# AdaLN-modulated block: two gated FFNs around an mLSTM and recurrent mixer

A Trainium2 kernel in Tile, and a series of changes to it. Each change is traced through the code, then its result is given.

The kernel runs `ffn`, `mixer` and `ffn` again over 256 rows of width 2048, with a residual and normalisation step in `boundary` after each. Weights arrive by DMA in 2048-column tiles of tag `raw` (4 slots); most are split into a high and a low F32R part and multiplied in three products that accumulate in 8 PSUM banks of tag `ps`. The modulation columns `adac` come from 144 `ada_tile` calls, each a DMA and one `tensor_tensor_reduce`; `tick` spreads them among the weight loads at a rate held in `credit`, and `ada_until` issues the rest where they are needed. `gated` leaves its two products in `u` tiles, and `later` holds the `turn` that writes them into `hth` and `htl` until two more `tile_done` calls have been traced (each `mov_w` makes one). Tile derives waits from the traced accesses, while `Pinned` engines and `issue_after` add order inside `boundary` and for the delayed turns.

## The inputs

The reference program's inputs, by name, type and shape:

~~~text
x: float32 [1, 256, 2048]
c: float32 [1, 2048]
w_ada: float32 [1, 2048, 18432]
b_ada: float32 [1, 18432]
ffn1_w13: float32 [1, 2048, 11264]
ffn1_w2: float32 [1, 5632, 2048]
w_in: float32 [1, 2048, 6152]
b_in: float32 [1, 6152]
mlstm_norm_g: float32 [1, 4, 256]
rg_conv_w: float32 [1, 4, 1024]
rg_conv_b: float32 [1, 1024]
rg_wa: float32 [1, 8, 128, 128]
rg_ba: float32 [1, 1024]
rg_wx: float32 [1, 8, 128, 128]
rg_bx: float32 [1, 1024]
rg_lambda: float32 [1, 1024]
w_out: float32 [1, 2048, 2048]
ffn2_w13: float32 [1, 2048, 11264]
ffn2_w2: float32 [1, 5632, 2048]
ln_g: float32 [1, 3, 2048]
ln_b: float32 [1, 3, 2048]
~~~

## The kernel

This version passes the check below. Parts that the changes do not touch are left out, as marked.

~~~python
from contextlib import ExitStack, contextmanager
from itertools import chain
import numpy as np
import concourse.bass as bass
import concourse.tile as tile
from concourse import mybir
from concourse._compat import with_exitstack
from concourse.masks import make_identity
F32 = mybir.dt.float32
F32R = mybir.dt.float32r
AF = mybir.ActivationFunctionType
ALU = mybir.AluOpType
P = 128
D = 2048
S = 256
KT = D // P
NT = S // P
DFF = 5632
NFF = DFF // P
H = 4
DH = 256
CW = 4
RG_C = 8.0
ALPHA = float(2.0 ** 0.25)
EPS = 1e-5
GRP = 8
STAGES = (2, 4, 5, 5)
RAMP = 32
EARLY = (0, 1, 2)
RAMP_RATE = (1.0, 0.63, 0.6, 0.6)
FFN1_RATE = 0.68
MIX_RATE = 0.76
FFN2_RATE = 0.3
MOD_ACT = (3, 2)
SLOT = 2176
AFF = 1536
NORM_DVE = 1024
@with_exitstack
def block_kernel(ctx: ExitStack, tc: tile.TileContext, a: dict, out: bass.AP):
    nc = tc.nc
    cst = ctx.enter_context(tc.tile_pool(name="cst", bufs=1))
    big = ctx.enter_context(tc.tile_pool(name="big", bufs=1))
    wp = ctx.enter_context(tc.tile_pool(name="wp", bufs=1))
    psp = ctx.enter_context(tc.tile_pool(name="psp", bufs=8, space=bass.MemoryType.PSUM))
    sm = ctx.enter_context(tc.tile_pool(name="sm", bufs=4))
    ph = ctx.enter_context(tc.tile_pool(name="ph", bufs=1))
    dram = ctx.enter_context(tc.tile_pool(name="dram", bufs=1, space=bass.MemoryType.DRAM))
    def slot(name, dtype=F32):
        return ph.tile([P, SLOT], dtype, tag="slot", bufs=6, name=name)
    def spare():
        return [slot(w, F32R)[:, 0:2048] for w in ("sh", "sl")]
    def bank(name):
        return psp.tile([P, 512], F32, tag="ps", name=name)
    def raw_tile(name):
        return wp.tile([P, 2048], F32, tag="raw", bufs=4, name=name)
    credit = [0.0, 0.0]
    fine = [False]
    def load(src, name, into=None):
        tick()
        raw = raw_tile("r" + name)
        nc.sync.dma_start(raw, src)
        return raw, name, into
    def split(tile, act, low):
        raw, name, into = tile
        hi, lo = into() if into else [wp.tile([P, 2048], F32R, tag=w, bufs=3, name=w[0] + name) for w in ("hi", "lo")]
        step = 512 if fine[0] else 2048
        cols = [slice(c, c + step) for c in range(0, 2048, step)]
        for w in cols:
            act.copy(cut(hi, w), like(raw[:, w], hi))
        for w in cols:
            low.tensor_sub(cut(lo, w), like(raw[:, w], lo), cut(hi, w).bitcast(F32))
        return hi, lo
    def load_w(src, name, into=None):
        return split(load(src, name, into), nc.scalar, nc.vector)
    def cut(t, w):
        return t[:, w] if len(t.shape) == 2 else t[:, w.start // P:w.stop // P, :]
    def like(ap, t):
        return ap if len(t.shape) == 2 else ap.rearrange("p (a b) -> p a b", b=P)
    class Pinned:
        def __init__(self, engine):
            self.engine = engine
            self.last = None
        def __getattr__(self, op):
            def issue(*args, **kw):
                self.last = getattr(self.engine, op)(*args, **kw)
                tc.keep_in_program_order(self.last)
                return self.last
            return issue
    V, A, G, T = (Pinned(e) for e in (nc.vector, nc.scalar, nc.gpsimd, nc.tensor))
    @contextmanager
    def behind():
        with ExitStack() as stack:
            for e in (V, A, G):
                stack.enter_context(tc.issue_after(e.last.ins))
            yield
    ident = cst.tile([P, P], F32, name="ident")
    make_identity(nc, ident)
    mhalf = cst.tile([P, 1], F32, name="mhalf")
    nc.gpsimd.memset(mhalf, -0.5)
    def rows_of(ps, col):
        for k in range(4):
            nc.tensor.transpose(ps[:, k * P:(k + 1) * P], col[:, k:k + 1].to_broadcast([P, P]), ident)
    scb = big.tile([P, D], F32, name="scb")
    sc = cst.tile([P, KT], F32, name="sc")
    nc.scalar.dma_start(sc, a["c"])
    nc.scalar.activation(sc, sc, AF.Silu)
    for n in range(4):
        ps = bank(f"pc{n}")
        rows_of(ps, sc[:, 4 * n:4 * n + 4])
        nc.scalar.copy(scb[:, n * 512:(n + 1) * 512], ps)
    x = big.tile([P, NT, D], F32, name="x")
    u2 = big.tile([P, KT, 2, S], F32R, name="u2")
    uh, ul = u2[:, :, 0, :], u2[:, :, 1, :]
    badac = cst.tile([P, 3, 3, KT], F32, name="badac")
    adac = cst.tile([P, 3, 3, KT], F32, name="adac")
    modc = adac[:, :, 0:2, :]
    gate = big.tile([P, D], F32, name="gate")
    todo = list(enumerate(_ada_tiles()))
    def ada_tile():
        i, (s, j, kt) = todo.pop(0)
        raw = raw_tile(f"ada{i}")
        nc.sync.dma_start(raw, a["w_ada"][i])
        nc.vector.tensor_tensor_reduce(raw, raw, scb, 1.0, badac[:, s, j, kt:kt + 1], ALU.mult, ALU.add,
                                       adac[:, s, j, kt:kt + 1])
    def ada_until(s, j, kt):
        while any(key == (s, j, kt) for _, key in todo):
            ada_tile()
    def tick():
        credit[0] += credit[1]
        while todo and credit[0] >= 1.0:
            credit[0] -= 1.0
            ada_tile()
    def gate_rows(s, weight):
        pt = bank(f"adag{s}")
        nc.tensor.transpose(pt[0:KT, 0:P], adac[:, s, 2, :], ident)
        row = sm.tile([KT, P], F32, tag="grow", bufs=1, name=f"grow{s}")
        nc.scalar.mul(row, pt[0:KT, 0:P], weight)
        line = dram.tile([1, D], F32, name=f"line{s}")
        nc.gpsimd.dma_start(line.rearrange("o (k p) -> (o k) p", p=P), row)
        nc.gpsimd.dma_start(gate, line.to_broadcast([P, D]))
    def rstd_of(var, name):
        v = sm.tile([P, 1], F32, tag="ve", name="ve" + name)
        nc.gpsimd.tensor_scalar_add(v, var, EPS)
        r = sm.tile([P, 1], F32, tag="rs", name="rs" + name)
        nc.gpsimd.tensor_tensor(r, v, mhalf, op=ALU.pow)
        return r
    def stats_of(src, name):
        st = sm.tile([P, 4, 6], F32, tag="st", name="st" + name)
        for n in range(4):
            nc.vector.bn_stats(st[:, n, :], src[:, n * 512:(n + 1) * 512])
        return st
    def aggr(st, name):
        mv = sm.tile([P, 2], F32, tag="mv", name="mv" + name)
        nc.vector.bn_aggr(mv, st.rearrange("p a b -> p (a b)"))
        return mv, rstd_of(mv[:, 1:2], name)
    def moments(st, nm):
        mv, r = aggr(st, nm)
        b = sm.tile([P, 1], F32, tag="nb", name="nb" + nm)
        nc.scalar.mul(b, mv[:, 0:1], -1.0)
        nc.scalar.activation(b, b, AF.Copy, scale=r)
        return mv, r, b
    def normed(st, t, n, nm, on_vector=0):
        mv, r, b = moments(st, nm)
        for k in range(0, D, 512):
            c = slice(k, k + 512)
            if k < on_vector:
                nc.vector.tensor_scalar(n[:, c], x[:, t, c], mv[:, 0:1], r, op0=ALU.subtract, op1=ALU.mult)
            else:
                nc.scalar.activation(n[:, c], x[:, t, c], AF.Identity, bias=b, scale=r)
    def modulate(s, ns, k0, k):
        for kt in range(k0, k0 + k, 2):
            w = min(2, k0 + k - kt)
            ps = bank(f"tu{s}_{kt}")
            for j in range(w):
                for t in range(NT):
                    nc.tensor.transpose(ps[:, j * S + t * P:j * S + (t + 1) * P],
                                        ns[t][:, (kt + j) * P:(kt + j + 1) * P], ident)
            u = sm.tile([P, 2, S], F32, tag="u", bufs=2, name=f"u{s}_{kt}")
            for j in range(w):
# ... lines 180 to 184 left out
    def ln_rows(s):
        gb = []
        for w in ("ln_g", "ln_b"):
            r = raw_tile(f"{w}{s}")
            nc.sync.dma_start(r, a[w][s:s + 1, :].to_broadcast([P, D]))
            gb.append(r)
        return gb
    def stat_w(ps, hl, w0=0, k0=0, k=KT, first=True, last=True):
        hi, lo = hl
        for j in range(k):
            w = slice(w0 + j * P, w0 + (j + 1) * P)
            st = first and j == 0
            sp = last and j == k - 1
            nc.tensor.matmul(ps, hi[:, w], uh[:, k0 + j, :], start=st, stop=False)
            nc.tensor.matmul(ps, hi[:, w], ul[:, k0 + j, :], start=False, stop=False)
            nc.tensor.matmul(ps, lo[:, w], uh[:, k0 + j, :], start=False, stop=sp)
    def stat_u(ps, hl):
        hi, lo = hl
        for k in range(KT):
            w = slice(k * P, (k + 1) * P)
            nc.tensor.matmul(ps, hi[:, w], u2[:, k].rearrange("p w b -> p (w b)"), start=k == 0, stop=False)
            nc.tensor.matmul(ps[:, 0:S], lo[:, w], uh[:, k, :], start=False, stop=k == KT - 1)
    def mov_t(ps, hl, acth, actl, k0, t, first, last):
        hi, lo = hl
        tk = slice(t * P, (t + 1) * P)
        for j in range(4):
            w = slice(j * 512, (j + 1) * 512)
            o = like(ps, hi)
            nc.tensor.matmul(o, acth[:, k0 + j, tk], cut(hi, w), start=first and j == 0, stop=False)
            nc.tensor.matmul(o, acth[:, k0 + j, tk], cut(lo, w), start=False, stop=False)
            mm = nc.tensor.matmul(o, actl[:, k0 + j, tk], cut(hi, w), start=False, stop=last and j == 3)
        return mm
    pend = []
    def later(tiles, work):
        pend.append([tiles, work])
    def tile_done(mm):
        for p in pend:
            p[0] -= 1
        while pend and pend[0][0] <= 0:
            with tc.issue_after(mm.ins):
                pend.pop(0)[1]()
    def flush():
        while pend:
            pend.pop(0)[1]()
    def mov_w(pss, hl, acth, actl, k0, first, last):
        for t in range(NT):
            mm = mov_t(pss[t], hl, acth, actl, k0, t, first, last)
        tile_done(mm)
    def half(t):
        return lambda: [u[:, :, t * P:(t + 1) * P] for u in (uh, ul)]
    def rows(k):
        return lambda: [u2[:, i:i + 4].rearrange("p a w b -> p (a w b)") for i in (k, k + 4)]
    def residual(s, t, n, y, sts):
        c = slice(n * 512, (n + 1) * 512)
        g = sm.tile([P, 512], F32, tag="gy", bufs=2, name=f"gy{s}{t}{n}")
        nc.vector.tensor_mul(g, y, gate[:, c])
        (nc.gpsimd if sts else nc.vector).tensor_add(x[:, t, c], x[:, t, c], g)
        if sts:
            nc.vector.bn_stats(sts[t][:, n, :], x[:, t, c])
    def scale_x():
        for t in range(NT):
            A.mul(x[:, t, :], x[:, t, :], ALPHA)
    def rstd_in_order(var, nm, sign=1.0):
        v = sm.tile([P, 1], F32, tag="ve", name="ve" + nm)
        G.tensor_scalar(v, var, sign, EPS, op0=ALU.mult, op1=ALU.add)
        r = sm.tile([P, 1], F32, tag="rs", name="rs" + nm)
        G.tensor_tensor(r, v, mhalf, op=ALU.pow)
        return r
    def boundary(s, ps, hls, order, mm, sts, following):
# ... lines 254 to 259 left out
        if following:
            late = [k for k in range(4) if k not in ready]
            fw.update((k, load(tiles[k], f"{nm}{k}")) for k in late)
            sbt = sm.tile([P, 2], F32, tag="sb", bufs=1, name=f"sb{s}")
            sb, sbs = sbt[:, 0:1], sbt[:, 1:2]
        def products(t):
            for n in order[t]:
                if (t, n) not in ps:
                    ps[t, n] = bank(f"tl{s}{t}{n}")
                mm(ps[t, n], t, n)
        def take(t, n):
            gy = sm.tile([P, 512], F32, tag="gy", bufs=2, name=f"gy{s}{t}{n}")
            V.tensor_mul(gy, ps[t, n], gate[:, cs[n]])
            yield
            V.tensor_add(x[:, t, cs[n]], x[:, t, cs[n]], gy)
            yield
            V.bn_stats(sts[t][:, n, :], x[:, t, cs[n]])
            yield
        def norm(t):
            mv = sm.tile([P, 2], F32, tag="mv", name=f"mvp{s}{t}")
            V.bn_aggr(mv, sts[t].rearrange("p a b -> p (a b)"))
            r = rstd_in_order(mv[:, 1:2], f"p{s}{t}")
            sq = sm.tile([P, 2, 4], F32, tag="sq", bufs=2, name=f"sq{s}{t}")
            for c in cs:
                V.scalar_tensor_tensor(x[:, t, c], x[:, t, c], mv[:, 0:1], g[:, c], op0=ALU.subtract, op1=ALU.mult)
                yield
            for n, c in enumerate(cs):
                if following:
                    V.scalar_tensor_tensor(x[:, t, c], x[:, t, c], r, b[:, c], op0=ALU.mult, op1=ALU.add,
                                           accum_out=sq[:, 0, n:n + 1])
                    junk = sm.tile([P, 512], F32, tag="u", bufs=2, name=f"junk{s}{t}{n}")
                    A.activation(junk, x[:, t, c], AF.Square, bias=sbs, scale=D ** -0.5,
                                 accum_out=sq[:, 1, n:n + 1])
                else:
                    V.scalar_tensor_tensor(x[:, t, c], x[:, t, c], r, b[:, c], op0=ALU.mult, op1=ALU.add)
                    nc.sync.dma_start(out[t * P:(t + 1) * P, c], x[:, t, c])
                yield
            if following:
                tot = sm.tile([P, 4], F32, tag="tot", bufs=2, name=f"tot{s}{t}")
                V.tensor_reduce(tot[:, 0:2], sq, op=ALU.add, axis=mybir.AxisListType.X)
                V.tensor_scalar(tot[:, 2:3], tot[:, 0:1], 1.0 / D, sb, op0=ALU.mult, op1=ALU.add)
                V.scalar_tensor_tensor(tot[:, 3:4], tot[:, 2:3], tot[:, 2:3], tot[:, 1:2], op0=ALU.mult,
                                       op1=ALU.subtract)
                r = rstd_in_order(tot[:, 3:4], f"n{s}{t}", -1.0)
                nm_ = sm.tile([P, 2], F32, tag="nb", name=f"nbn{s}{t}")
                A.activation(nm_[:, 0:1], tot[:, 2:3], AF.Identity, bias=sb, scale=-1.0)
                A.activation(nm_[:, 1:2], nm_[:, 0:1], AF.Copy, scale=r)
                mrb[t] = nm_[:, 0:1], r, nm_[:, 1:2]
                yield
        def n_of(t, n, k):
            m, r, nb = mrb[t]
            if k == 0:
                V.tensor_scalar(n[:, cs[k]], x[:, t, cs[k]], m, r, op0=ALU.add, op1=ALU.mult)
            else:
                A.activation(n[:, cs[k]], x[:, t, cs[k]], AF.Identity, bias=nb, scale=r)
        def turned(t, n, k):
            pt = bank(f"tu{s}{t}_{k}")
            for j in range(4):
                T.transpose(pt[:, j * P:(j + 1) * P], n[:, (4 * k + j) * P:(4 * k + j + 1) * P], ident)
            return pt
        def u_of(t, pt, k, u=None):
            whole = u is not None
            if not whole:
                u = sm.tile([P, 4, P], F32, tag="u", bufs=2, name=f"u{s}{t}_{k}")
            for j in range(4):
                h, m = (modc[:, s + 1, i, 4 * k + j:4 * k + j + 1] for i in range(2))
                A.activation(u[:, j, :], pt[:, j * P:(j + 1) * P], AF.Identity, bias=h, scale=m)
            if not whole:
                split_u(t, u, k)
        def split_u(t, u, k):
            tk = slice(t * P, (t + 1) * P)
            A.copy(uh[:, 4 * k:4 * k + 4, tk], u)
            V.tensor_sub(ul[:, 4 * k:4 * k + 4, tk], u, uh[:, 4 * k:4 * k + 4, tk].bitcast(F32))
        def whole_t(ps, raw, u, last):
            for j in range(4):
                nc.tensor.matmul(ps, u[:, j, :], raw[:, cs[j]], start=False, stop=last and j == 3)
        def takes(t, ns):
            for n in ns:
                yield from take(t, n)
        def run(steps, m=100):
            for _ in range(m):
                if next(steps, steps) is steps:
                    return
# ... lines 343 to 373 left out
        def first(k):
            if k in late:
                whole_t(ps0, fw[k][0], un[k], k == 3)
            else:
                mov_t(ps0, fw[k], uh, ul, k * 4, 0, k == 0, k == 3)
# ... lines 379 to 410 left out
    def new_stats(s):
        return [sm.tile([P, 4, 6], F32, tag="sts", bufs=2, name=f"sts{s}{t}") for t in range(NT)]
    def ffn(s, w13, w2, start, following=None):
# ... lines 414 to 419 left out
        def new_h(gi):
            hts[gi] = [slot(f"{w}{gi}", F32R)[:, 0:GRP * S].rearrange("p (a b) -> p a b", a=GRP) for w in ("hth", "htl")]
        def rows_block(b, pg=None):
            i = 8 * (b - b0)
            if pg is None:
                pg = [bank(f"fg{s}{b}{t}") for t in range(NT)]
                for k in range(4):
                    mov_w(pg, load_w(w13[i + k], f"fg{s}_{b}{k}"), uh, ul, k * 4, k == 0, k == 3)
            pv = [bank(f"fv{s}{b}{t}") for t in range(NT)]
            for k in range(4):
                mov_w(pv, load_w(w13[i + 4 + k], f"fv{s}_{b}{k}"), uh, ul, k * 4, k == 0, k == 3)
            if 4 * b // GRP not in hts:
                new_h(4 * b // GRP)
            gated(b, pg, pv)
        def gated(b, g, v, fresh=None):
            sg = []
            for t in range(NT):
                w = sm.tile([P, 512], F32, tag="u", bufs=2, name=f"sg{s}{b}{t}")
                nc.scalar.activation(w, g[t], AF.Silu)
                nc.vector.tensor_mul(w, w, v[t])
                sg.append(w)
            later(2, lambda: turn(b, sg, fresh))
        def turn(b, sg, fresh=None):
# ... lines 443 to 446 left out
            for t in range(NT):
# ... lines 448 to 452 left out
                nc.scalar.copy(hth[:, i:i + 4, tk], ps)
                nc.vector.tensor_sub(htl[:, i:i + 4, tk], ps, hth[:, i:i + 4, tk].bitcast(F32))
        units = RAMP // 2
        blocks = RAMP // 4
        room, sgs = {}, {}
        def rooms():
            extra = [slot(f"extra{i}")[:, 0:D] for i in range(2)]
            homes = [None, extra[0], extra[1], yacc[0], gate, yacc[1], x[:, 0, :], x[:, 1, :]]
            for b in range(1, blocks):
                q4 = [homes[b][:, 512 * i:512 * (i + 1)] for i in range(4)]
                room[2 * b], room[2 * b + 1] = q4[0:2], q4[2:4]
        def ramp(ns):
# ... lines 465 to 468 left out
            for st, k in enumerate(STAGES):
                credit[:] = 0.0, RAMP_RATE[st]
                first, last = st == 0, st == len(STAGES) - 1
                if last:
# ... lines 473 to 475 left out
                def tile_of(i):
                    nonlocal n_w
                    if i not in hls:
                        hls[i] = load_w(a["w13_r"][n_w], f"ra{n_w}")
                        n_w += 1
                    return hls[i]
                def banks(q):
                    if q < 2:
                        if first:
                            kept[q] = [bank(f"kp{q}{t}") for t in range(NT)]
                        return kept[q]
                    return [bank(f"rp{st}_{q}{t}") for t in range(NT)]
                def products(q, pss, j0, nj):
                    a0, a1 = j0 == 0, j0 + nj == k
# ... lines 490 to 493 left out
                    for t in range(NT):
                        tk = slice(t * P, (t + 1) * P)
                        for j in range(j0, j0 + nj):
                            hi, lo = tile_of((q * k + j) // 4)
                            w = slice((q * k + j) % 4 * 512, (q * k + j) % 4 * 512 + 512)
                            nc.tensor.matmul(pss[t], uh[:, k0 + j, tk], hi[:, w], start=a0 and j == j0, stop=False)
                            nc.tensor.matmul(pss[t], uh[:, k0 + j, tk], lo[:, w], start=False, stop=False)
                            mm = nc.tensor.matmul(pss[t], ul[:, k0 + j, tk], hi[:, w], start=False,
                                                  stop=a1 and j == j0 + nj - 1)
                    return mm
                if first:
                    ada_until(0, 1, 0)
                    fine[0] = True
                    tile_of(0)
                    fine[0] = False
                    modulate(0, ns, 0, 1)
                    for q in EARLY:
# ... lines 511 to 559 left out
                    rows_block(b)
        def fetch():
            with tc.issue_after(evac[-1].ins):
                nc.scalar.dma_start(bq, a["b_s"])
                nc.scalar.dma_start(rgp, a["rgp"])
            for t in range(NT):
                nc.scalar.dma_start(x[:, t, :], a["x"][t * P:(t + 1) * P, :])
            scale_x()
        def g2(gi):
            grp = groups[gi]
            hth, htl = hts[gi]
            nk = len(grp) // 4
            for n in range(4):
                c = slice(n * 512, (n + 1) * 512)
                pss = [bank(f"py{gi}_{n}_{t}") for t in range(NT)]
                for k in range(nk):
                    kg = grp[0] // 4 + k
                    mov_w(pss, load_w(w2[kg * 4 + n], f"w2{s}_{kg}_{n}"), hth, htl, k * 4,
                          k == 0, k == nk - 1)
                for t in range(NT):
                    if gi == 0:
                        evac.append(nc.scalar.copy(yacc[t][:, c], pss[t]))
                    else:
                        nc.vector.tensor_add(yacc[t][:, c], yacc[t][:, c], pss[t])
        ps_last = {}
        def g2_kept(gi):
            hth, htl = hts[gi]
            for n in range(4):
                for t in range(NT):
                    ps_last[t, n] = bank(f"tl{s}{t}{n}")
                for k in range(2):
                    hl = load_w(w2[(2 * gi + k) * 4 + n], f"w2{s}_{2 * gi + k}_{n}")
                    mov_w([ps_last[t, n] for t in range(NT)], hl, hth, htl, k * 4, k == 0, False)
        done = 0
        if start is not None:
            ramp(start)
            credit[:] = 0.0, FFN1_RATE
            done = 2
            g2(0)
            flush()
        else:
            pg = nxt.pop()
            credit[:] = -2.0, FFN2_RATE
            rows_block(0, pg)
        for gi in range(done, len(groups)):
            g1(gi)
            if gi == 2 and not start:
                scale_x()
            if gi == len(groups) - 2:
                ada_until(s, 2, KT - 1)
                gate_rows(s, 0.5)
            if gi == len(groups) - 1:
                g2_kept(gi - 1)
            elif gi:
                g2(gi - 1)
                if gi == len(groups) - 2:
                    for t in range(NT):
                        for n in range(4):
                            residual(s, t, n, yacc[t][:, n * 512:(n + 1) * 512], None)
        if following:
            ada_until(s + 1, 1, KT - 1)
        hth, htl = hts[len(groups) - 1]
        credit[:] = 0.0, 0.0
        fine[0] = True
        hls = [load_w(w2[(NFF // 4 - 1) * 4 + n], f"w2{s}l{n}", (spare, half(0), half(1), None)[n]) for n in range(4)]
        boundary(s, ps_last, hls, ((0, 1, 2, 3), (3, 0, 1, 2)),
                 lambda ps, t, n: mov_t(ps, hls[n], hth, htl, 0, t, False, True), sts, following)
    def log1p_exp_neg(dst, src, z, q):
        nc.vector.scalar_tensor_tensor(z, src, -1.0, src, op0=ALU.mult, op1=ALU.max)
        nc.scalar.activation(z, z, AF.Exp, scale=-1.0)
        nc.vector.tensor_scalar_add(q, z, 2.0)
        nc.vector.reciprocal(q, q)
        nc.vector.tensor_mul(z, z, q)
        nc.vector.tensor_mul(q, z, z)
        nc.vector.tensor_scalar_mul(dst, q, 1.0 / 17)
        for k in (15, 13, 11, 9, 7, 5, 3):
            nc.vector.scalar_tensor_tensor(dst, dst, 1.0 / k, q, op0=ALU.add, op1=ALU.mult)
        nc.vector.scalar_tensor_tensor(dst, dst, 1.0, z, op0=ALU.add, op1=ALU.mult)
        nc.vector.tensor_scalar_mul(dst, dst, 2.0)
    bq = cst.tile([P, 33], F32, name="bq")
    rgp = cst.tile([P, 8, 8], F32, name="rgp")
    spt = cst.tile([P, 5, 8], F32, name="spt")
    sp8, nsp8 = spt[:, 0, :], spt[:, 1, :]
    def softplus_lambda():
        lam = rgp[:, 7, :]
        log1p_exp_neg(sp8, lam, spt[:, 2, :], spt[:, 3, :])
        nc.vector.tensor_scalar(spt[:, 4, :], lam, -1.0, 0.0, op0=ALU.mult, op1=ALU.max)
        nc.vector.tensor_add(sp8, sp8, spt[:, 4, :])
        nc.vector.tensor_scalar_mul(sp8, sp8, RG_C)
        nc.vector.tensor_scalar_mul(nsp8, sp8, -1.0)
    def mixer(following):
        s = 1
        def v8(tile):
            return tile[:, 0:8 * S].rearrange("p (a b) -> p a b", a=8)
        def causal():
            nc.gpsimd.memset(msk, 0.0)
            nc.gpsimd.affine_select(out=msk, in_=msk, compare_op=ALU.is_ge, fill=-1e30, base=0,
                                    pattern=[[1, S]], channel_multiplier=-1)
        def proj(i0, n, dst, after=None):
            for i in range(n):
                ps = bank(f"pj{i0 + i}")
                stat_u(ps, load_w(a["w_s"][i0 + i], f"s{i0 + i}"))
                nc.scalar.activation(dst[:, i, -S:], ps[:, 0:S], AF.Identity, bias=bq[:, i0 + i:i0 + i + 1])
                nc.vector.tensor_add(dst[:, i, -S:], dst[:, i, -S:], ps[:, S:])
                if after and i in after:
                    after[i]()
        def brow(src, c, name):
            r = sm.tile([P, 512], F32, tag="gy", bufs=2, name=name)
            nc.scalar.dma_start(r, src[:, c].to_broadcast([P, 512]))
            return r
        for n in range(2):
            c = slice(n * 512, (n + 1) * 512)
            w = [a["w_vo"][8 + n * 4 + k] for k in range(4)]
            if n == 0:
                pss = nxt.pop()
                credit[:] = -2.0, MIX_RATE
                og = slot("og")[:, 0:2048].rearrange("p (t d) -> p t d", t=NT)
            else:
                pss = [bank(f"po{n}{t}") for t in range(NT)]
                for k in range(4):
                    mov_w(pss, load_w(w[k], f"o{n}{k}"), uh, ul, k * 4, k == 0, k == 3)
            with behind():
                bias = brow(a["b_vo"], slice(1024 + n * 512, 1024 + (n + 1) * 512), f"bo{n}")
# ... lines 683 to 687 left out
        ggt = slot("gg")
        pif = bank("pif")
        stat_w(pif[:, :S], load_w(a["w_s"][0], "if"))
        ig, fg, lf, z4, q4 = [ggt[0:4, i * S:(i + 1) * S] for i in range(5)]
# ... lines 692 to 696 left out
        gs, mt = misc[0:4, 768:768 + S], misc[0:4, 1792:1792 + S]
        nc.gpsimd.memset(ones, 1.0)
        gcol = sm.tile([P, 64], F32, tag="gcol", bufs=1, name="gcol")[:, 0:8]
        emc = sm.tile([P, 8], F32, tag="emc", bufs=1, name="emc")
        def gates():
            nc.scalar.activation(ig, pif[0:4, :S], AF.Identity, bias=bq[0:4, 0:1])
            nc.scalar.activation(fg, pif[32:36, :S], AF.Identity, bias=bq[32:36, 0:1])
            log1p_exp_neg(lf, fg, z4, q4)
            nc.vector.scalar_tensor_tensor(lf, fg, 0.0, lf, op0=ALU.min, op1=ALU.subtract)
            nc.vector.tensor_tensor_scan(fc, ones, lf, 0.0, op0=ALU.mult, op1=ALU.add)
            nc.vector.tensor_sub(gs, ig, fc)
            nc.vector.tensor_tensor_scan(mx, ones, gs, 0.0, op0=ALU.mult, op1=ALU.max)
            nc.vector.tensor_scalar_mul(nmx, mx, -1.0)
            nc.vector.tensor_add(mt, fc, mx)
        def gate_cols():
            pcol = bank("pcol")
            for t in range(NT):
                T.transpose(pcol[:, t * 4:t * 4 + 4], gs[:, t * P:(t + 1) * P], ident[0:4, 0:4])
                T.transpose(pcol[:, 8 + t * 4:12 + t * 4], mt[:, t * P:(t + 1) * P], ident[0:4, 0:4])
            nc.vector.tensor_copy(gcol, pcol[:, 0:8])
            nc.scalar.activation(emc, pcol[:, 8:16], AF.Exp, scale=-1.0)
# ... lines 718 to 721 left out
        def conv():
            for n in range(8):
                nc.vector.tensor_scalar(xc[:, n, :], xr[:, n, 0:S], rgp[:, 0, n:n + 1], rgp[:, 4, n:n + 1],
                                        op0=ALU.mult, op1=ALU.add)
                for tap in range(1, CW):
                    nc.vector.scalar_tensor_tensor(xc[:, n, :], xr[:, n, tap:tap + S], rgp[:, tap, n:n + 1],
                                                   xc[:, n, :], op0=ALU.mult, op1=ALU.add)
        def rg_gates():
            wax = raw_tile("wax").rearrange("p (a b) -> p a b", a=16)
            nc.sync.dma_start(wax, a["wax"])
            for n in range(8):
                pr = bank(f"pr{n}")
                nc.tensor.matmul(pr[:, 0:S], wax[:, n, :], xc[:, n, :], start=True, stop=True)
                nc.tensor.matmul(pr[:, S:], wax[:, 8 + n, :], xc[:, n, :], start=True, stop=True)
                nc.scalar.activation(rr[:, n, :], pr[:, 0:S], AF.Sigmoid, bias=rgp[:, 5, n:n + 1])
                nc.scalar.activation(ii[:, n, :], pr[:, S:], AF.Sigmoid, bias=rgp[:, 6, n:n + 1])
        def recurrence():
            for n in range(0, 8, 2):
# ... lines 740 to 744 left out
                sq = sm.tile([P, 2, S], F32, tag="u", bufs=2, name=f"sq{n}")
# ... lines 746 to 748 left out
            nc.vector.tensor_mul(ii, ii, xc)
            nc.gpsimd.memset(rr[:, :, 0:1], 0.0)
            nc.vector.tensor_tensor_scan(hr.rearrange("p a b -> p (a b)"), rr.rearrange("p a b -> p (a b)"),
                                         ii.rearrange("p a b -> p (a b)"), 0.0, op0=ALU.mult, op1=ALU.add)
        def rg_out():
            for n in range(0, 8, 2):
                b = slice(n, n + 2)
                t2 = sm.tile([P, 2, S], F32, tag="u", bufs=2, name=f"t2{n}")
                nc.vector.tensor_mul(t2, gg[:, b, :], gg[:, b, :])
                nc.vector.tensor_scalar(t2, t2, 0.044715, 1.0, op0=ALU.mult, op1=ALU.add)
                nc.vector.tensor_mul(t2, t2, gg[:, b, :])
                nc.scalar.activation(t2, t2, AF.Tanh, scale=float(np.sqrt(2.0 / np.pi)))
                nc.vector.scalar_tensor_tensor(t2, t2, 1.0, gg[:, b, :], op0=ALU.add, op1=ALU.mult)
                nc.vector.scalar_tensor_tensor(t2, t2, 0.5, hr[:, b, :], op0=ALU.mult, op1=ALU.mult)
                nc.scalar.copy(rh[:, b, :], t2)
                nc.vector.tensor_sub(rl[:, b, :], t2, rh[:, b, :].bitcast(F32))
        nc.gpsimd.memset(xr[:, :, 0:3], 0.0)
        proj(1, 8, xr, {1: gates})
        scale_x()
# ... lines 768 to 771 left out
        rg_out()
        ada_until(1, 2, KT - 1)
        gate_rows(1, 1.0)
        v = slot("v")[:, 0:NT * H * (DH + 1)].rearrange("p (t h d) -> p t h d", t=NT, h=H)
        for n in range(2):
            pss = [bank(f"pv{n}{t}") for t in range(NT)]
            bias = brow(a["b_vo"], slice(n * 512, (n + 1) * 512), f"bv{n}")
            for k in range(4):
                mov_w(pss, load_w(a["w_vo"][n * 4 + k], f"v{n}{k}"), uh, ul, k * 4, k == 0, k == 3)
            if n == 0:
                nc.gpsimd.memset(v[:, :, :, DH:DH + 1], 1.0)
            for t in range(NT):
                nc.vector.tensor_add(v[:, t, 2 * n:2 * n + 2, 0:DH],
# ... lines 785 to 788 left out
        def head(h, qt_):
            dw = dw2[h % 2]
            pm = bank(f"pm{h}")
            nc.tensor.matmul(pm[:, :S], ident[0:4, h:h + 1].to_broadcast([4, P]), nmx, start=True, stop=True)
            nc.vector.scalar_tensor_tensor(dw[:, 0:S], pm[:, :S], gcol[:, h:h + 1], msk,
                                           op0=ALU.add, op1=ALU.min)
            nc.vector.scalar_tensor_tensor(dw[:, S:S + P], pm[:, P:S], gcol[:, 4 + h:5 + h], msk[:, 0:P],
                                           op0=ALU.add, op1=ALU.min)
            nc.scalar.activation(dw, dw, AF.Exp)
            pk = bank(f"pk{h}")
            for j in range(2):
                nc.tensor.matmul(pk[:, 0:S], kt_[:, 2 * h + j, 0:P], qt_[:, j, :], start=j == 0, stop=j == 1)
            for j in range(2):
                nc.tensor.matmul(pk[:, S:S + P], kt_[:, 2 * h + j, P:S], qt_[:, j, P:S], start=j == 0, stop=j == 1)
            nc.vector.scalar_tensor_tensor(dw, pk[:, 0:S + P], DH ** -0.5, dw, op0=ALU.mult, op1=ALU.mult)
            return dw
        def head_out(h, dw):
            for t in range(NT):
                pn = bank(f"pn{h}{t}")
                for sb in range(t + 1):
                    w = dw[:, t * P:(t + 1) * P] if sb == 0 else dw[:, S:S + P]
                    nc.tensor.matmul(pn[:, 0:DH + 1], w, v[:, sb, h, :], start=sb == 0, stop=sb == t)
                nm = f"{h}{t}"
                rd = sm.tile([P, 1], F32, tag="rd", name="rd" + nm)
# ... lines 813 to 816 left out
                st = sm.tile([P, 6], F32, tag="hst", name="hst" + nm)
                nc.vector.bn_stats(st, pn[:, 0:DH])
                mv = sm.tile([P, 2], F32, tag="hmv", name="hmv" + nm)
                nc.vector.bn_aggr(mv, st)
                ve = sm.tile([P, 1], F32, tag="hve", name="hve" + nm)
# ... lines 822 to 827 left out
        def head_split(h):
            pt = bank(f"pt{h}")
            for j in range(2):
                for t in range(NT):
                    nc.tensor.transpose(pt[:, j * S + t * P:j * S + (t + 1) * P],
                                        og[:, t, h * DH + j * P:h * DH + (j + 1) * P], ident)
            pt = pt.rearrange("p (a b) -> p a b", a=2)
            dh = uh[:, 2 * h:2 * h + 2, :]
            nc.scalar.copy(dh, pt)
            nc.vector.tensor_sub(ul[:, 2 * h:2 * h + 2, :], pt, dh.bitcast(F32))
        sts = new_stats(s)
        pss = {}
        def out_tile(n, k, first, last):
            if first:
                pss[n] = [bank(f"pw{n}{t}") for t in range(NT)]
            ah, al = (uh, ul) if k < 2 else (rh, rl)
            mov_w(pss[n], load_w(a["w_out"][k * 4 + n], f"wo{n}{k}"), ah, al, k % 2 * 4, first, last)
            if last:
                for t in range(NT):
                    residual(s, t, n, pss[n][t], sts)
        dws = {}
        for h in range(H):
            qt_ = sm.tile([P, 2, S], F32, tag="u", bufs=2, name=f"qt{h}")
# ... lines 851 to 854 left out
                dws[h - 1] = head(h - 1, qts)
            qts = qt_
        out_tile(0, 2, True, False)
        head_out(H - 2, dws[H - 2])
        dws[H - 1] = head(H - 1, qts)
        out_tile(0, 3, False, False)
        head_out(H - 1, dws[H - 1])
        out_tile(1, 2, True, False)
        for h in range(H):
            head_split(h)
        out_tile(1, 3, False, False)
        for n in range(2):
            out_tile(n, 0, False, False)
            out_tile(n, 1, False, True)
        for i, k in enumerate((2, 3, 0, 1)):
            out_tile(2, k, i == 0, i == 3)
        ada_until(2, 1, KT - 1)
        credit[:] = 0.0, 0.0
        fine[0] = True
        order = ((2, 3, 0, 1), (2, 0, 3, 1))
        hls = {k: load_w(a["w_out"][k * 4 + 3], f"wo3{k}", {1: rows(8), 3: spare}.get(k)) for k in order[0]}
        def last(ps, t, n):
            for i, k in enumerate(order[t]):
                ah, al = (uh, ul) if k < 2 else (rh, rl)
                mov_t(ps, hls[k], ah, al, k % 2 * 4, t, i == 0, i == 3)
        boundary(s, {}, hls, ((3,), (3,)), last, sts, following)
    def start():
        nc.scalar.dma_start(badac.rearrange("p a b c -> p (a b c)"), a["b_ada"])
        nc.vector.tensor_scalar_add(badac[:, :, 1, :], badac[:, :, 1, :], 1.0)
        ada_tile()
        for t in range(NT):
            for c in range(0, D, 1024):
                nc.sync.dma_start(x[:, t, c:c + 1024], a["x"][t * P:(t + 1) * P, c:c + 1024])
        n0 = [slot(f"n0{t}")[:, 0:D] for t in range(NT)]
        mom = [moments(stats_of(x[:, t, :], f"x{t}"), f"x{t}") for t in range(NT)]
        def norm(c):
            for t in range(NT):
                mv, r, b = mom[t]
                nc.scalar.activation(n0[t][:, c], x[:, t, c], AF.Identity, bias=b, scale=r)
        norm(slice(0, STAGES[0] * P))
        return n0, lambda: norm(slice(STAGES[0] * P, D))
    nxt = []
    ffn(0, a["w13_1"], a["w2_1"], start, (a["w_vo"][8:12], "o0", (0, 2, 1), (2,)))
    softplus_lambda()
    mixer((a["w13_2"][0:4], "fg", (0, 1), (1,)))
    ffn(2, a["w13_2"], a["w2_2"], None)
def _ada_tiles():
    out = [(0, j, kt) for kt in range(KT) for j in range(2)] + [(0, 2, kt) for kt in range(KT)]
    out += [(1, j, kt) for kt in range(KT) for j in range(2)] + [(1, 2, kt) for kt in range(KT)]
    out += [(2, j, kt) for kt in range(KT) for j in range(2)] + [(2, 2, kt) for kt in range(KT)]
    return out
def _cols(w):
    k, n = w.shape
    return np.ascontiguousarray(w.reshape(k // P, P, n // P, P).transpose(2, 1, 0, 3)).reshape(n // P, P, k)
def _rows(w):
    k, n = w.shape
    return np.ascontiguousarray(w.reshape(k // 512, 4, P, n // 512, 512).transpose(0, 3, 2, 1, 4)).reshape(
        k // 512, n // 512, P, 2048)
def _chan(v):
    return np.ascontiguousarray(v.reshape(-1, P).T)
def _layout(x, c, w_ada, b_ada, ffn1_w13, ffn1_w2, w_in, b_in, mlstm_norm_g, rg_conv_w, rg_conv_b, rg_wa, rg_ba,
            rg_wx, rg_bx, rg_lambda, w_out, ffn2_w13, ffn2_w2, ln_g, ln_b):
    o = {}
    o["x"] = np.ascontiguousarray(x[0])
    o["c"] = _chan(c[0])
    w = w_ada[0].reshape(D, 3, 3, KT, P).transpose(1, 2, 3, 4, 0)
    o["w_ada"] = np.stack([w[t] for t in _ada_tiles()])
    o["b_ada"] = _chan(b_ada[0])
    for i, (w13, w2) in enumerate(((ffn1_w13, ffn1_w2), (ffn2_w13, ffn2_w2)), 1):
        o[f"w13_{i}"] = np.concatenate([
            _rows(np.ascontiguousarray(w13[0][:, c + v:c + v + 512])).reshape(-1, P, 2048)
            for c in range(RAMP * P if i == 1 else 0, DFF, 512) for v in (0, DFF)])
        o[f"w2_{i}"] = _rows(w2[0]).reshape(-1, P, 2048)
    w = ffn1_w13[0].reshape(KT, P, 2, DFF // 512, 512)[:, :, :, :RAMP // 4]
    k0, tiles = 0, []
    for k in STAGES:
# ... lines 931 to 956 left out
def kernel(**inputs):
    import concourse.bacc as _bacc
    from concourse.bass_utils import run_bass_kernel_spmd as _run
    arrays = {f"in_{k}": v for k, v in _layout(**{k: np.asarray(v) for k, v in inputs.items()}).items()}
    nc = _bacc.Bacc("TRN2", target_bir_lowering=False, num_devices=1)
    aps = {k[3:]: nc.dram_tensor(k, v.shape, mybir.dt.from_np(v.dtype), kind="ExternalInput").ap()
           for k, v in arrays.items()}
    o = nc.dram_tensor("out_dram", (S, D), F32, kind="ExternalOutput").ap()
    with tile.TileContext(nc, schedule_with_timeline_sim=True) as tc:
        block_kernel(tc, aps, o)
    r = _run(nc, [arrays], core_ids=[0])
    return np.asarray(r.results[0]["out_dram"]).reshape(1, S, D)
~~~

## The check

Each version is built for the chip and then run in the instruction-level simulator with its race detector on. The run must end, and the outputs must be finite and agree with the reference within bounds. A version can fail by a data race (a PSUM bank conflict among them), a semaphore race, a deadlock, NaN or inf, wrong values, a read of memory that it has not written, or a refusal by the build. The simulator fills memory that was never written with NaN and refuses most reads of bytes that still belong to an earlier tile. Tile gives a tile its slot at its first write; tiles of one tag take their slots in the order in which the code first writes them, while other ready work may be reordered; a deadlock over slots is found when the kernel is built.

## Change 1, to the kernel above

~~~diff
--- before.py
+++ after.py
@@ -28,8 +28,8 @@
 RAMP = 32
 EARLY = (0, 1, 2)
 RAMP_RATE = (1.0, 0.63, 0.6, 0.6)
-FFN1_RATE = 0.68
-MIX_RATE = 0.76
+FFN1_RATE = 0.6
+MIX_RATE = 0.55
 FFN2_RATE = 0.3
 MOD_ACT = (3, 2)
 SLOT = 2176
@@ -879,12 +879,12 @@
                 mov_t(ps, hls[k], ah, al, k % 2 * 4, t, i == 0, i == 3)
         boundary(s, {}, hls, ((3,), (3,)), last, sts, following)
     def start():
-        nc.scalar.dma_start(badac.rearrange("p a b c -> p (a b c)"), a["b_ada"])
-        nc.vector.tensor_scalar_add(badac[:, :, 1, :], badac[:, :, 1, :], 1.0)
         ada_tile()
         for t in range(NT):
             for c in range(0, D, 1024):
                 nc.sync.dma_start(x[:, t, c:c + 1024], a["x"][t * P:(t + 1) * P, c:c + 1024])
+        nc.scalar.dma_start(badac.rearrange("p a b c -> p (a b c)"), a["b_ada"])
+        nc.vector.tensor_scalar_add(badac[:, :, 1, :], badac[:, :, 1, :], 1.0)
         n0 = [slot(f"n0{t}")[:, 0:D] for t in range(NT)]
         mom = [moments(stats_of(x[:, t, :], f"x{t}"), f"x{t}") for t in range(NT)]
         def norm(c):
~~~

The change lowers `FFN1_RATE` and `MIX_RATE`, and moves the load of `badac` and its add of 1.0 below the first `ada_tile()` and the `x` loads. Two things are to be checked: whether `badac` is written before any `ada_tile()` reads it as its initial value, and whether `ada_until` completes the needed `adac` columns before `gate_rows` and `boundary` read them.

`start` now begins with `ada_tile()`; the DMA into `badac` and the add on `badac[:, :, 1, :]` are traced after it and after the four `x` loads. The head of `todo` is (0, 0, 0), so the call hands `badac[:, 0, 0, 0:1]` to `tensor_tensor_reduce` as the starting value of its sum.

Dependencies follow trace order. The reduce meets no earlier write of `badac` that it could wait for, while the later DMA becomes a write after a read and waits for the reduce. Column 0 of `badac` is therefore read on 128 partitions before its bytes are filled, and the simulator stops at a read of unwritten memory. A chip would be harmed too: `adac[:, 0, 0, 0:1]` would start from whatever the bytes held.

`ada_until` pops `todo` from the front until its key is gone and does not look at `credit`, so the lower rates leave more tiles to it and drop none. That place holds; the read in `start` breaks the version.

Verdict: it reads memory that it has not written, or goes out of bounds.

Result: the version read memory that it had not written, or went out of bounds.

~~~text
RuntimeError: Attempt to read data for sbuf tensor badac_112 (id: 12) accessed memory that's uninitialized
~~~

## Change 2, to the kernel above

~~~diff
--- before.py
+++ after.py
@@ -28,8 +28,8 @@
 RAMP = 32
 EARLY = (0, 1, 2)
 RAMP_RATE = (1.0, 0.63, 0.6, 0.6)
-FFN1_RATE = 0.68
-MIX_RATE = 0.76
+FFN1_RATE = 0.6
+MIX_RATE = 0.55
 FFN2_RATE = 0.3
 MOD_ACT = (3, 2)
 SLOT = 2176
~~~

The change lowers `FFN1_RATE` from 0.68 to 0.6 and `MIX_RATE` from 0.76 to 0.55, so fewer `ada_tile` calls are spread among the weight loads. Two things are to be checked: whether `ada_until` issues every remaining tile before `gate_rows` and `boundary` read its `adac` column, and whether the four `raw` slots still turn over without a circular wait when `ada_until` issues several tiles together.

`_ada_tiles` lists for each s the 32 keys with j of 0 and 1, ending in (s, 1, 15), then the 16 keys (s, 2, kt). `ada_until` pops from the front while its key is still in `todo` and never tests `credit`. `ada_until(s, 2, KT - 1)` and `ada_until(1, 2, KT - 1)` stand above the `gate_rows` calls; `ada_until(s + 1, 1, KT - 1)` and `ada_until(2, 1, KT - 1)` stand above the `boundary` calls whose `u_of` reads `modc[:, s + 1, i, ...]`. Each key is the last of its kind, so all 16 or 32 columns have earlier writers at any rate.

A modulation tile takes one of 4 `raw` slots and frees it after one `tensor_tensor_reduce`, whose other inputs `scb` and `badac` are written earlier. In a burst the fifth tile waits for the first tile's reduce. `load` calls `tick()` before `raw_tile`, so no tile waits for the load that triggered it. `credit[:] = 0.0, 0.0` precedes each `boundary` that has a successor, so its long-lived `raw` tiles meet no burst. Every slot wait of a modulation tile points back.

Verdict: it passes the check.

Result: the version passed the check.

## Change 3, to the kernel above

~~~diff
--- before.py
+++ after.py
@@ -596,7 +596,6 @@
             credit[:] = 0.0, FFN1_RATE
             done = 2
             g2(0)
-            flush()
         else:
             pg = nxt.pop()
             credit[:] = -2.0, FFN2_RATE
@@ -613,6 +612,7 @@
             elif gi:
                 g2(gi - 1)
                 if gi == len(groups) - 2:
+                    credit[:] = 0.0, 0.0
                     for t in range(NT):
                         for n in range(4):
                             residual(s, t, n, yacc[t][:, n * 512:(n + 1) * 512], None)
~~~

The change drops the `flush()` after `g2(0)` and sets `credit` to zero before the residual adds of the second-to-last group. Two things are to be checked: whether every `turn` held in `pend` is issued before code that reads its `hth` and `htl` or reuses its buffers, and whether `ada_until(s + 1, 1, KT - 1)` issues all tiles left in `todo` that `boundary` needs.

`gated` passes `turn` to `later(2, ...)`, and each `mov_w` ends in `tile_done(mm)`, which lowers every count by one. A turn queued in `rows_block` thus leaves `pend` at the second `mov_w` after its `gated`. With `GRP` at 8, `nk` is 2 and `g2(0)` makes 4 × 2 = 8 `mov_w` calls; turns that `gated` queued before it have already left `pend` in `ramp`, which calls `tile_done(mm)` after each unit, so they are issued without the `flush()`, and their `u` slots are released by code above the next `gated`. In the loop, for gi above 0, `g2(gi - 1)` or `g2_kept(gi - 1)` follows `g1(gi)` with 8 further `mov_w` calls; for gi of 0 the `rows_block` calls of `g1(1)` bring theirs. Group gi is therefore turned before `g2(gi)`, and the last group before `boundary` reads `hth` and `htl`.

After `credit[:] = 0.0, 0.0`, `tick` adds 0.0, so later loads issue no modulation tile. `ada_until(s + 1, 1, KT - 1)` tests only `todo` and pops through (s + 1, 1, 15), the last of the 32 columns that `boundary` reads through `modc`. Its tiles rotate through 4 `raw` slots, each freed by its own reduce. For s = 2, `ada_until(2, 2, KT - 1)` has already emptied `todo`.

Verdict: it passes the check.

Result: the version passed the check.

## Change 4, on top of change 2

~~~diff
--- before.py
+++ after.py
@@ -584,19 +584,20 @@
         ps_last = {}
         def g2_kept(gi):
             hth, htl = hts[gi]
+            for t in range(NT):
+                for n in range(4):
+                    ps_last[t, n] = bank(f"tl{s}{t}{n}")
             for n in range(4):
-                for t in range(NT):
-                    ps_last[t, n] = bank(f"tl{s}{t}{n}")
                 for k in range(2):
                     hl = load_w(w2[(2 * gi + k) * 4 + n], f"w2{s}_{2 * gi + k}_{n}")
-                    mov_w([ps_last[t, n] for t in range(NT)], hl, hth, htl, k * 4, k == 0, False)
+                    for t in range(NT):
+                        mov_t(ps_last[t, n], hl, hth, htl, k * 4, t, k == 0, False)
         done = 0
         if start is not None:
             ramp(start)
             credit[:] = 0.0, FFN1_RATE
             done = 2
             g2(0)
-            flush()
         else:
             pg = nxt.pop()
             credit[:] = -2.0, FFN2_RATE
@@ -879,12 +880,12 @@
                 mov_t(ps, hls[k], ah, al, k % 2 * 4, t, i == 0, i == 3)
         boundary(s, {}, hls, ((3,), (3,)), last, sts, following)
     def start():
-        nc.scalar.dma_start(badac.rearrange("p a b c -> p (a b c)"), a["b_ada"])
-        nc.vector.tensor_scalar_add(badac[:, :, 1, :], badac[:, :, 1, :], 1.0)
         ada_tile()
         for t in range(NT):
             for c in range(0, D, 1024):
                 nc.sync.dma_start(x[:, t, c:c + 1024], a["x"][t * P:(t + 1) * P, c:c + 1024])
+        nc.scalar.dma_start(badac.rearrange("p a b c -> p (a b c)"), a["b_ada"])
+        nc.vector.tensor_scalar_add(badac[:, :, 1, :], badac[:, :, 1, :], 1.0)
         n0 = [slot(f"n0{t}")[:, 0:D] for t in range(NT)]
         mom = [moments(stats_of(x[:, t, :], f"x{t}"), f"x{t}") for t in range(NT)]
         def norm(c):
~~~

The change has `g2_kept` create its banks first and call `mov_t` instead of `mov_w`, drops a `flush()`, and moves the `badac` setup below the first `ada_tile()`. Two things are to be checked: whether `badac` is written before `ada_tile()` reads it, and whether the last group's `turn` leaves `pend` with a bank free and before `boundary` reads `hth` and `htl`.

`start` calls `ada_tile()` above the DMA that fills `badac`, so its reduce would read `badac[:, 0, 0, 0:1]` unwritten. That fault needs the simulator to execute; a deadlock over slots is found while the kernel is built, so the second place is met first.

`gated` for block 10, the last of 11, fills both `u` slots with `sg` tiles and queues `turn` with count 2. `mov_w` calls `tile_done`; `g2_kept` now calls `mov_t`, and so does the lambda given to `boundary`. The next printed `mov_w` calls are the mixer's for `o10` and `o11`, where the count falls to 0, so `turn` is traced behind the last matmul of `o11`, after the reads of `hth` and `htl` in `boundary`.

In `norm(0)`, `junk` needs a `u` slot; 2 of 2 wait for `turn`. `turn` waits behind the `o11` matmuls, which read `uh` and `ul`. Those need `mrb`, hence `tot`, hence `sq[:, 1]`, which the `junk` activation fills: the circle closes. On `raw`, `ln_g`, `ln_b` and the late `o03` stay held by the stalled boundary, so `o10` has the last of 4 slots and `o11` waits behind it.

Verdict: it deadlocks.

Result: the version deadlocked.

~~~text
DeadlockException: Deadlock detected!
Tile ro11_5463 (needed by I-5464, InstDMACopy from kernel.py::61) is waiting for a slot of tag 'raw' of pool 'wp' (bufs=4); all of that tag's slots are held by ln_b0_4961, ln_g0_4959, ro03_4963, ro10_5433.
Tile junk000_5123 (needed by I-5124, InstActivation from kernel.py::85) is waiting for a slot of tag 'u' of pool 'sm' (bufs=2); all of that tag's slots are held by sg0100_4640, sg0101_4643.
If the tiles on a line above must be live at the same time, raise bufs= for their tag or give some of them another tag.
  line 966, in kernel: with tile.TileContext(nc, schedule_with_timeline_sim=True) as tc:
~~~
